# Two modulated residual layers: gated convolution, spatial gating, final RMS norm

A Trainium2 kernel in raw Bass, and a series of changes to it. Each change is traced through the code, then its result is given.

The sync engine streams 4 KiB-per-partition weight slots into the four-deep ring `raw`, and ACT and the vector engine cut each product weight into `w_hi` and `w_lo`, so that a product is three float32r matmuls accumulated in PSUM. The first norm sums squares into `ssum`, takes the power on Pool and spreads the result with a diagonal matmul. ACT then applies scale and shift in the four slots of `tmp`, and the tiles are cut into `h_hi` and `h_lo` for the PE. Layer 0 gates and convolves, layer 1 gates across the sequence, and both update `x` in place before a last norm. Engines are ordered only by counting semaphores such as `h_cut`, `hi_cut`, `consumed`, `blocks` and `sq_added`, whose thresholds are worked out from the raises made so far.

## The inputs

The reference program's inputs, by name, type and shape:

~~~text
x: float32 [1, 512, 1024]
c: float32 [1, 1024]
norm_g: float32 [2, 1024]
w_mod: float32 [2, 1024, 3072]
b_mod: float32 [2, 3072]
a_w_in: float32 [1, 1024, 8192]
a_w_conv: float32 [1, 2048, 3]
a_w_out: float32 [1, 2048, 1024]
b_w_in: float32 [1, 1024, 6144]
b_ln_g: float32 [1, 2048]
b_ln_b: float32 [1, 2048]
b_w_s: float32 [1, 8, 128, 128]
b_b_s: float32 [1, 8, 128]
b_w_out: float32 [1, 2048, 1024]
final_g: float32 [1024]
~~~

## The kernel

This version passes the check below. Parts that the changes do not touch are left out, as marked.

~~~python
from contextlib import ExitStack
import numpy as np
import concourse.bass as bass
from concourse import mybir
F32 = mybir.dt.float32
F32R = mybir.dt.float32r
ACT = mybir.ActivationFunctionType
ALU = mybir.AluOpType
P = 128
D = 1024
S = 512
E = 2048
KD = D // P
KE = E // P
NCH = S // P
HALF = S // 2
EPS = 1e-6
SLOT = 1024
RING = 4
N_RSQRT = 6
X_STEPS = KD + 2 + 1
SQ_STEPS = KD + 2 + 1
SQ_START = KD - 1
FREE = 2
WARM = (16, 10, 10)
LEAD = 3
PAIRS = KE // 2
DPAIRS = KD // 2
W_AOUT = 8 * PAIRS
W_BV = W_AOUT + 4 * DPAIRS
W_BUZ = W_BV + 16
W_BOUT = W_BUZ + 4 * PAIRS
W_END = W_BOUT + 4 * DPAIRS
Q_END = 4 * DPAIRS + 4 * PAIRS + W_END
Q_MINUS_W = Q_END - W_END
START_ORDER = ["s0", "s0", "s0", "s0", 0, "s1", "s1", 2, "s1", "s1", 1, "s2", "s2", "s2", "s2", 3, "s3", "s3", 5, "s3",
               "s3", 4, "m0", 6, "m1", 7, "m2", "m3", 8, 9, 10]
S_AT = [[q for q, what in enumerate(START_ORDER) if what == f"s{kp}"] for kp in range(4)]
CUT_ORDER = [what for what in START_ORDER if not isinstance(what, str)]
Q_START = len(START_ORDER)
A_ORDER = ["m0", 0, 1, "m1", 2, 3, "m2", 4, "m3", 5, 6, 7]
A_MOD_AT = [A_ORDER.index(f"m{k}") for k in range(4)]
A_W_AT = [A_ORDER.index(k) for k in range(8)]
A_Q0 = Q_START - len(A_ORDER)
C_NORM = 0
C_BMOD = C_NORM + 2 * KD
C_C = C_BMOD + 6 * KD
C_LNG = C_C + KD
C_LNB = C_LNG + KE
C_FG = C_LNB + KE
C_CONV = C_FG + KD
N_COL = C_CONV + 3 * KE
def build(nc, stream, xt, cols_d, wst_d, bs_d, out):
    ctx = ExitStack()
    with ctx:
        def sb(name, shape, dt=F32):
            return ctx.enter_context(nc.sbuf_tensor(name, shape, dt))
        def sem(name):
            return ctx.enter_context(nc.semaphore(name))
# ... lines 60 to 62 left out
        x = sb("x", [P, KD, S])
        h_hi = sb("h_hi", [P, KD, S], F32R)
        h_lo = sb("h_lo", [P, KD, S], F32R)
        y_hi = sb("y_hi", [P, KE, S], F32R)
        y_lo = sb("y_lo", [P, KE, S], F32R)
# ... lines 68 to 72 left out
        bs_bc = sb("bs_bc", [P, 8 * P])
        tmp = sb("tmp", [P, 4, S])
        work = sb("work", [P, 2, S])
        ssum = sb("ssum", [P, S])
        term = sb("term", [P, 2, P])
# ... lines 78 to 89 left out
        pp = [ctx.enter_context(nc.psum_tensor(f"pp{b}", [P, S], F32)) for b in range(4)]
        p_small = ctx.enter_context(nc.psum_tensor("p_small", [P, S], F32))
        p_rstd = ctx.enter_context(nc.psum_tensor("p_rstd", [P, S], F32))
        p_sv = [ctx.enter_context(nc.psum_tensor(f"p_sv{u}", [P, S], F32)) for u in range(2)]
# ... lines 94 to 103 left out
        sq_ready = sem("sq_ready")
        sq_added = sem("sq_added")
        stat_sum, var_ready, power_ready = sem("stat_sum"), sem("var_ready"), sem("power_ready")
        half_done = sem("half_done")
        diag_ready, rstd_bc = sem("diag_ready"), sem("rstd_bc")
        rstd_copied = sem("rstd_copied")
        amp_ready = sem("amp_ready")
        h_scaled = sem("h_scaled")
        h_made, h_hi_cut, h_cut = sem("h_made"), sem("h_hi_cut"), sem("h_cut")
        cg_ready, xh_used, sz_ready, bg_used = sem("cg_ready"), sem("xh_used"), sem("sz_ready"), sem("bg_used")
        y_cut = sem("y_cut")
        x_updated = sem("x_updated")
        v_gelu, v_cut = sem("v_gelu"), sem("v_cut")
        u_gelu = sem("u_gelu")
        vn_cut, sv_done, sv_used = sem("vn_cut"), sem("sv_done"), sem("sv_used")
        z_silu = sem("z_silu")
        out_ready, out_sent = sem("out_ready"), sem("out_sent")
        dve_step = sem("dve_step")
        def q_round(q):
            return 16 * (q // RING + 1)
        ALL = slice(0, S)
        halves = [slice(0, HALF), slice(HALF, S)]
        p_half = [p_rstd, p_sv[0]]
        free_at_start = {"act": [sz_ready, u_gelu, z_silu], "pe": [sv_done, blocks], "dve": [bg_used, y_cut, x_updated, v_cut]}
        block = ctx.enter_context(nc.Block())
        @block.sync
        def _(sp):
            for k in range(4):
                sp.dma_start(x[:, 2 * k:2 * k + 2, :], xt[:, 2 * k:2 * k + 2, :]).then_inc(x_in[k], 16)
            for q in range(RING):
                sp.dma_start(raw[:, q, :], stream[q, :, :]).then_inc(landed[q], 16)
            with sp.Fori(1, Q_END // RING) as r:
                for j in range(RING):
                    sp.wait_ge(consumed, RING * r + (j - RING + 1))
                    sp.dma_start(raw[:, j, :], stream[RING * r + j, :, :]).then_inc(landed[j], 16)
            for n in range(KD):
                half, k = n // DPAIRS, 2 * (n % DPAIRS)
                sp.wait_ge(out_ready, 2 * n + 2)
                at = slice(HALF * half, HALF * (half + 1))
                sp.dma_start(out[:, k:k + 2, at], x[:, k:k + 2, at]).then_inc(out_sent, 16)
            sp.wait_ge(out_sent, 16 * KD)
        @block.gpsimd
        def _(pool):
            pool.memset(ident[:, :], 0.0).then_inc(consts, 1)
            pool.memset(ones[:, :], 1.0).then_inc(consts, 1)
            pool.wait_ge(consts, 2)
            pool.affine_select(out=ident[:, :], in_=ident[:, :], compare_op=ALU.not_equal, fill=1.0, base=0,
                               pattern=[[-1, P]], channel_multiplier=1).then_inc(consts, 1)
            pool.memset(minus_half[:, :], -0.5).then_inc(consts, 1)
            pool.wait_ge(consts, 4)
            for k in range(N_RSQRT):
                pool.wait_ge(var_ready, k + 1)
                pool.tensor_tensor(small[:, 2, :], small[:, 0, :], minus_half[:, :], ALU.pow).then_inc(power_ready, 1)
                if k == 0:
                    pool.wait_ge(rstd_copied, 1)
                    for kt in range(2, KD):
                        if kt >= 4:
                            pool.wait_ge(h_cut, kt - 3)
                        pool.tensor_tensor(tmp[:, kt % 4, :], x[:, kt, :], work[:, 1, :],
                                           ALU.mult).then_inc(h_scaled, 1)
                if k in (0, 2):
                    pool.wait_ge(stat_sum, k + 1)
                    pool.memset(ssum[:, :], 0.0).then_inc(sq_added, 1)
        @block.scalar
        def _(act):
            for s in free_at_start["act"]:
                act.sem_inc(s, FREE)
            act.dma_start(cols[:, :], cols_d[:, :]).then_inc(cols_in, 16)
            def cut_hi(w, slot, land, first=False):
                act.wait_ge(landed[slot[1]], land)
                if not first:
                    act.wait_ge(blocks, 2 * w - (2 * LEAD - FREE))
                act.activation(w_hi[:, slot[0], :], raw[:, slot[1], :], ACT.Copy).then_inc(hi_cut, 1)
            def cut_hi_start(w):
                q = START_ORDER.index(w)
                cut_hi(w, (w % 4, q % 4), q_round(q), first=w < LEAD)
            def cut_hi_late(n, s):
                w = s + LEAD
                cut_hi(4 * n + w, (w % 4, w % 4), 16 * (n + Q_MINUS_W // 4 + w // 4 + 1))
            def h_pair(layer, done, kp, at):
                for k in (2 * kp, 2 * kp + 1):
                    act.wait_ge(h_scaled, done + k + 1)
                    act.activation(tmp[:, k % 4, at], tmp[:, k % 4, at], ACT.Identity,
                                   scale=amp[:, KD * layer + k:KD * layer + k + 1],
                                   bias=mod[:, 3 * KD * layer + k:3 * KD * layer + k + 1]).then_inc(h_made, 1)
                    act.wait_ge(h_made, done + k + 1)
                    act.activation(h_hi[:, k, at], tmp[:, k % 4, at], ACT.Copy).then_inc(h_hi_cut, 1)
            for k in range(KD):
                act.wait_ge(x_in[k // 2], 16)
                if k >= 4:
                    act.wait_ge(sq_added, 1 + k % 2)
                act.activation(tmp[:, k % 4, :], x[:, k, :], ACT.Square).then_inc(sq_ready, 1)
                if k == 1:
                    act.wait_ge(cols_in, 16)
                    act.activation(silu_c[:, :], cols[:, C_C:C_C + KD], ACT.Silu).then_inc(sc_ready, 1)
            for kp, before, after in ((0, [0], [2]), (1, [1], []), (2, [3], [5]), (3, [4], [6])):
                for w in before:
                    cut_hi_start(w)
                if kp == 0:
                    act.wait_ge(consts, 3)
                    act.wait_ge(power_ready, 1)
                    act.wait_ge(sq_added, SQ_START)
                    for st in range(NCH):
                        ins = act.activation(work[:, 0, P * st:P * (st + 1)], ident[:, :], ACT.Copy,
                                             scale=small[:, 2, st:st + 1])
                    ins.then_inc(diag_ready, 1)
                    act.wait_ge(h_scaled, 2)
                    act.activation(work[:, 1, :], p_rstd[:, :], ACT.Copy).then_inc(rstd_copied, 1)
                act.wait_ge(amp_ready, kp + 1)
                h_pair(0, 0, kp, ALL)
                for w in after:
                    cut_hi_start(w)
            act.dma_start(rs_bc[:, :], wst_d[:, :]).then_inc(ws_in, 16)
            act.dma_start(bs_bc[:, :], bs_d[:, :]).then_inc(bs_in, 16)
            for u in range(2):
                act.wait_ge(blocks, FREE + 9)
                act.wait_ge(h_cut, KD)
                act.activation(tmp[:, 2 + u, :], pp[u][:, :], ACT.Copy).then_inc(cg_ready, 1)
            cut_hi_start(7)
            cut_hi_start(8)
            for u in range(2):
                act.wait_ge(blocks, FREE + 10 + u + 1)
                act.activation(tmp[:, u, :], p_sv[u][:, :], ACT.Silu).then_inc(sz_ready, 1)
            cut_hi_start(9)
            cut_hi_start(10)
            with act.Fori(1, PAIRS) as i:
                for s in range(8):
                    q = A_Q0 + A_W_AT[s]
                    cut_hi(8 * i + (s + LEAD), ((s + LEAD) % 4, q % 4), 48 * i + q_round(q))
                    if s == 2:
                        act.wait_ge(y_cut, 2 * i + FREE)
                        for u in range(2):
                            act.wait_ge(blocks, 16 * i + (FREE + 2 + u + 1))
                            act.activation(tmp[:, 2 + u, :], pp[u][:, :], ACT.Copy).then_inc(cg_ready, 1)
                    if s == 6:
                        for u in range(2):
                            act.wait_ge(blocks, 16 * i + (FREE + 10 + u + 1))
                            act.activation(tmp[:, u, :], pp[u][:, :], ACT.Silu).then_inc(sz_ready, 1)
            def square_x(layer, j):
                for u in range(2):
                    act.wait_ge(x_updated, 2 * j + (X_STEPS * layer + FREE + u + 2))
                    act.wait_ge(sq_added, 2 * j + (SQ_START + SQ_STEPS * layer + 1))
                    act.activation(tmp[:, 2 + u, :], x[:, bass.ds(2 * j + u, 1), :], ACT.Square).then_inc(sq_ready, 1)
            def square_half(layer, half):
                for u in range(2):
                    act.wait_ge(x_updated, X_STEPS * layer + FREE + 1 + 6 + 2 * half + u + 1)
                    if half == 1:
                        act.wait_ge(sq_added, SQ_START + SQ_STEPS * layer + 1 + 6 + 2)
                    act.activation(work[:, 1, HALF * u:HALF * (u + 1)], x[:, 6 + u, halves[half]],
                                   ACT.Square).then_inc(sq_ready, 1)
            act.wait_ge(ws_in, 16)
            act.activation(ws_hi[:, :], rs_bc[:, :], ACT.Copy).then_inc(ws_hi_cut, 1)
            act.wait_ge(consts, 3)
            act.activation(ones_r[:, :], ones[:, :], ACT.Copy).then_inc(ws_hi_cut, 1)
            with act.Fori(0, DPAIRS - 1) as j:
                for s in range(4):
                    cut_hi_late(j + W_AOUT // 4, s)
                square_x(0, j)
            act.wait_ge(rs_summed, 1)
            for n in range(2):
                act.activation(rs_bc[:, n * S:(n + 1) * S], p_sv[n][:, :], ACT.Copy).then_inc(sv_used, 1)
            last = W_AOUT // 4 + DPAIRS - 1
            cut_hi_late(last, 0)
            square_half(0, 0)
            for s in range(1, 4):
                cut_hi_late(last, s)
            h_pair(1, KD, 0, halves[0])
            h_pair(1, KD, 1, halves[0])
            square_half(0, 1)
# ... lines 273 to 277 left out
            def v_gelus(c, sts, wait):
                for st in sts:
                    act.wait_ge(*wait(st))
                    act.activation(tmp[:, st, :], pp[st][:, :], ACT.Gelu).then_inc(v_gelu, 1)
            act.wait_ge(h_cut, 3 * KD)
            v_gelus(0, (0, 1), lambda st: (half_done, 3))
            for s in range(1, 4):
# ... lines 285 to 291 left out
            with act.Fori(0, PAIRS) as i:
                for s in range(4):
                    cut_hi_late(i + W_BUZ // 4, s)
                    if s == 2:
                        act.wait_ge(v_cut, 16 + FREE)
                        act.wait_ge(y_cut, 2 * i + (KE + FREE))
                        for u in range(2):
                            act.wait_ge(blocks, 8 * i + (FREE + 2 * W_BUZ + 2 + u + 1))
                            act.activation(tmp[:, 2 + u, :], pp[u][:, :], ACT.Gelu).then_inc(u_gelu, 1)
                for u in range(2):
                    act.wait_ge(blocks, 8 * i + (FREE + 2 * W_BUZ + 6 + u + 1))
                    act.activation(tmp[:, u, :], pp[2 + u][:, :], ACT.Silu).then_inc(z_silu, 1)
            with act.Fori(0, DPAIRS - 1) as j:
                for s in range(4):
                    cut_hi_late(j + W_BOUT // 4, s)
                square_x(1, j)
            cut_hi_late(W_BOUT // 4 + DPAIRS - 1, 0)
            square_half(1, 0)
            square_half(1, 1)
        @block.tensor
        def _(pe):
            for s in free_at_start["pe"]:
                pe.sem_inc(s, FREE)
            def unit(out, stationary, rhs_hi, rhs_lo, kts, first, last):
                for n, kt in enumerate(kts):
                    hi, lo = stationary(n)
                    pe.matmul(out, hi, rhs_hi(kt), start=first and n == 0, stop=False)
                    pe.matmul(out, hi, rhs_lo(kt), start=False, stop=False)
                    mm = pe.matmul(out, lo, rhs_hi(kt), start=False, stop=last and n == len(kts) - 1)
                return mm
            def weights(ring, u, width=256):
                return lambda n: tuple(a[:, ring, width * n + P * u:width * n + P * (u + 1)] for a in (w_hi, w_lo))
            def rows(a, at=ALL):
                return lambda kt: a[:, kt, at]
            def mod_columns(pairs, used):
                pe.wait_ge(consumed, used)
                for col, parts in pairs:
                    for n, part in enumerate(parts):
                        mm = pe.matmul(p_small[:, col:col + 1], part, ones[:, 0:1], start=n == 0,
                                       stop=n == len(parts) - 1)
                mm.then_inc(acc_used, 1)
            def group_columns(n, used):
                mod_columns([(2 * n + t, [acc[:, n, P * t:P * (t + 1)]]) for t in range(2)], used)
            def half_sums(half, added):
                pe.wait_ge(sq_added, added)
                for st in range(2):
                    at = slice(HALF * half + P * st, HALF * half + P * (st + 1))
                    mm = pe.matmul(p_half[half][:, st:st + 1], ssum[:, at], ones[:, 0:1], start=True, stop=True)
                mm.then_inc(stat_sum, 1)
            def broadcast(out, n, at):
                pe.wait_ge(diag_ready, n)
                pe.matmul(out, ones[:, :], work[:, 0, at], start=True, stop=True).then_inc(rstd_bc, 1)
            def start_columns(kp):
                mod_columns([(4 * kp + t, [acc[:, kp % 2, P * t:P * (t + 1)]]) for t in range(4)], S_AT[kp][3] + 1)
            def keep_clock(n):
                for _ in range(n):
                    pe.matmul(pp[3][:, 0:P], ones[:, :], ones[:, :], start=True, stop=True)
            pe.wait_ge(consts, 3)
            pe.wait_ge(sq_ready, 2)
            keep_clock(WARM[0])
            pe.wait_ge(sq_added, SQ_START)
            for st in range(NCH):
                mm = pe.matmul(p_rstd[:, st:st + 1], ssum[:, P * st:P * (st + 1)], ones[:, 0:1], start=True, stop=True)
            mm.then_inc(stat_sum, 1)
            keep_clock(WARM[1])
            broadcast(p_rstd[:, :], 1, ALL)
            start_columns(0)
            keep_clock(WARM[2])
            for kp in range(4):
                w = (0, 1, 3, 4)[kp]
                pe.wait_ge(consumed, START_ORDER.index(w) + 1)
                for n in range(2):
                    k = 2 * kp + n
                    pe.wait_ge(h_cut, k + 1)
                    for b in range(2):
                        for u in range(2):
# ... lines 368 to 411 left out
            def out_slot(layer, w0, j, s):
                pe.wait_ge(consumed, 4 * j + (w0 + s + Q_MINUS_W + 1))
                pe.wait_ge(y_cut, KE * layer + 4 * (s + 1) + FREE)
            def out_product(layer, w0, j):
                for s in range(4):
                    out_slot(layer, w0, j, s)
                    for u in range(2):
                        if s == 0:
                            pe.wait_ge(x_updated, 2 * j + (X_STEPS * layer + FREE + u))
                        unit(pp[u][:, :], weights(s, u), rows(y_hi), rows(y_lo), range(4 * s, 4 * s + 4), s == 0,
                             s == 3).then_inc(blocks, 1)
# ... lines 423 to 452 left out
            def v_tile(st, s, n):
                kt = 2 * s + n
                left_hi, left_lo = (a[:, kt, P * st:P * (st + 1)] for a in (h_hi, h_lo))
                right_hi, right_lo = (a[:, s, S * n:S * (n + 1)] for a in (w_hi, w_lo))
                pe.matmul(pp[st][:, :], left_hi, right_hi, start=kt == 0, stop=False)
                pe.matmul(pp[st][:, :], left_hi, right_lo, start=False, stop=False)
                return pe.matmul(pp[st][:, :], left_lo, right_hi, start=False, stop=kt == KD - 1)
            for half in range(2):
# ... lines 461 to 464 left out
                for s in range(4):
                    pe.wait_ge(consumed, W_BV + s + Q_MINUS_W + 1)
                    for n in range(2):
                        pe.wait_ge(h_cut, KD * (1 + half) + 2 * s + n + 1)
                        for st in (2 * half, 2 * half + 1):
                            mm = v_tile(st, s, n)
# ... lines 471 to 519 left out
        def _(dve):
# ... lines 521 to 523 left out
            def step(ins):
                ins.then_inc(dve_step, 1)
                at[0] = at[0] + 1
                return at[0]
            def after(n):
                dve.wait_ge(dve_step, n)
            def loop(start, end, steps, body):
                base = at[0]
                with dve.Fori(start, end) as i:
                    at[0] = i * steps + (base - start * steps)
                    body(i)
                at[0] = base + (end - start) * steps
            def f32(ap):
                return ap.bitcast(F32)
            def cut_lo(n, slot):
                dve.wait_ge(hi_cut, n)
                dve.tensor_tensor(w_lo[:, slot[0], :], raw[:, slot[1], :], f32(w_hi[:, slot[0], :]),
                                  ALU.subtract).then_inc(consumed, 1)
            def cut_lo_start(w):
                cut_lo(CUT_ORDER.index(w) + 1, (w % 4, START_ORDER.index(w) % 4))
            def cut_lo_late(n, s):
                w = s + LEAD
                cut_lo(4 * n + (w + 1), (w % 4, w % 4))
            start_at = [0]
            def start_tile(kp, kt):
                q, n = S_AT[kp][kt // 2], kt % 2
                a, w = acc[:, kp % 2, :], raw[:, q % 4, S * n:S * (n + 1)]
                if n == 0:
                    dve.wait_ge(landed[q % 4], q_round(q))
                    if kt:
                        dve.wait_ge(consumed, S_AT[kp][kt // 2 - 1] + 1)
                else:
                    after(start_at[0])
# ... lines 557 to 565 left out
            def start_tiles(kp, *kts):
                for kt in kts:
                    start_tile(kp, kt)
            def mod_slot(rq, land, half, buf, used, wait_acc=None):
                dve.wait_ge(landed[rq], land)
# ... lines 571 to 574 left out
                for n in range(4):
                    kt = 4 * half + n
                    w = raw[:, rq, 256 * n:256 * (n + 1)]
                    a = acc[:, buf, 0:256]
                    if kt == 0:
                        ins = dve.tensor_scalar(a, w, silu_c[:, kt:kt + 1], None, ALU.mult)
                    else:
                        if n:
                            after(at[0])
                        ins = dve.scalar_tensor_tensor(out=a, in0=w, scalar=silu_c[:, kt:kt + 1], in1=a,
                                                       op0=ALU.mult, op1=ALU.add)
                    if n < 3:
                        step(ins)
                    else:
                        ins.then_inc(consumed, 1)
            def add_squares(layer, n, src, where):
                dve.wait_ge(sq_ready, n + (KD + (SQ_STEPS - 1) * layer))
                dve.wait_ge(sq_added, n + (SQ_START + SQ_STEPS * layer))
                dve.tensor_tensor(ssum[:, where], ssum[:, where], src, ALU.add).then_inc(sq_added, 1)
            def rsqrt(k, src, scale, n):
                dve.tensor_scalar(small[:, 0, 0:n], src, scale, EPS, ALU.mult, ALU.add).then_inc(var_ready, 1)
            def diagonals(k, n, first):
                dve.wait_ge(power_ready, k)
                for st in range(n):
                    ins = dve.tensor_scalar(work[:, 0, P * (first + st):P * (first + st + 1)], ident[:, :],
                                            small[:, 2, st:st + 1], None, ALU.mult)
                    if st < n - 1:
                        step(ins)
                ins.then_inc(diag_ready, 1)
            def scale_pair(done, kp, rstd, where):
                for k in (2 * kp, 2 * kp + 1):
                    scale_tile(k, rstd, where)
            def scale_tile(k, rstd, where):
                dve.tensor_tensor(tmp[:, k % 4, where], x[:, k, where], rstd, ALU.mult).then_inc(h_scaled, 1)
            def cut_h_pair(done, kp, where):
                for k in (2 * kp, 2 * kp + 1):
                    cut_h_tile(done, k, where)
            def cut_h_tile(done, k, where):
                dve.wait_ge(h_hi_cut, done + k + 1)
                dve.tensor_tensor(h_lo[:, k, where], tmp[:, k % 4, where], f32(h_hi[:, k, where]),
                                  ALU.subtract).then_inc(h_cut, 1)
            sums = (ssum[:, :], work[:, 0, :])
            for k in range(2, KD):
                dve.wait_ge(sq_ready, k + 1)
                if k >= 4:
                    dve.wait_ge(sq_added, k - 3)
                dve.tensor_tensor(sums[k % 2], sums[k % 2] if k >= 4 else tmp[:, k % 2, :], tmp[:, k % 4, :],
                                  ALU.add).then_inc(sq_added, 1)
            dve.wait_ge(sc_ready, 1)
            start_tiles(0, 0)
            dve.wait_ge(sq_added, KD - 2)
            dve.tensor_tensor(ssum[:, :], ssum[:, :], work[:, 0, :], ALU.add).then_inc(sq_added, 1)
            start_tiles(0, 1, 2)
            dve.wait_ge(stat_sum, 1)
            rsqrt(1, p_rstd[:, 0:NCH], 1.0 / D, NCH)
            start_tiles(0, 3, 4, 5, 6, 7)
            cut_lo_start(0)
            dve.wait_ge(rstd_bc, 1)
            scale_pair(0, 0, p_rstd[:, :], ALL)
            for kp in range(4):
                if kp:
                    cut_lo_start((0, 1, 3, 4)[kp])
                dve.wait_ge(acc_used, kp + 1)
                k = 2 * kp
                n = step(dve.scalar_tensor_tensor(out=amp[:, k:k + 2], in0=p_small[:, 4 * kp:4 * kp + 2], scalar=1.0,
                                                  in1=cols[:, C_BMOD + KD + k:C_BMOD + KD + k + 2],
                                                  op0=ALU.add, op1=ALU.add))
                m = step(dve.tensor_tensor(mod[:, k:k + 2], p_small[:, 4 * kp + 2:4 * kp + 4],
                                           cols[:, C_BMOD + k:C_BMOD + k + 2], ALU.add))
                after(m)
                dve.tensor_tensor(amp[:, k:k + 2], amp[:, k:k + 2], cols[:, C_NORM + k:C_NORM + k + 2],
                                  ALU.mult).then_inc(amp_ready, 1)
                if kp < 3:
                    start_tiles(kp + 1, 0, 1)
                cut_h_tile(0, 2 * kp, ALL)
                if kp < 3:
                    start_tiles(kp + 1, 2, 3)
                cut_h_tile(0, 2 * kp + 1, ALL)
                if kp % 2 == 0:
                    cut_lo_start((2, 5)[kp // 2])
                if kp < 3:
                    start_tiles(kp + 1, 4, 5, 6, 7)
            def group_slot(i, k):
                if isinstance(i, int):
                    q = START_ORDER.index(f"m{k}")
                    mod_slot(q % 4, q_round(q), k % 2, k // 2, q, 4 if k % 2 == 0 else None)
                else:
                    q = A_Q0 + A_MOD_AT[k]
                    mod_slot(q % 4, 48 * i + q_round(q), k % 2, k // 2, 12 * i + q,
                             2 * i + (3 + k // 2) if k % 2 == 0 else None)
            def convolve(i, u, n, t):
                w = cols[:, bass.ds(2 * i + (C_CONV + KE * t + u), 1)]
                if t == 1:
                    dve.wait_ge(xh_used, 2 * i + (u + 1))
                    return step(dve.tensor_scalar(work[:, u, :], tmp[:, 2 + u, :], w, None, ALU.mult))
                after(n)
                to, fro = ((1, S), (0, S - 1)) if t == 0 else ((0, S - 1), (1, S))
                return step(dve.scalar_tensor_tensor(out=work[:, u, to[0]:to[1]], in0=tmp[:, 2 + u, fro[0]:fro[1]],
                                                     scalar=w, in1=work[:, u, to[0]:to[1]],
                                                     op0=ALU.mult, op1=ALU.add))
            def layer_a(i):
                first = isinstance(i, int)
                def cut(s):
                    if first:
                        cut_lo_start(s + LEAD)
                    else:
                        q = A_Q0 + A_W_AT[s]
                        cut_lo(8 * i + (s + LEAD + 1), ((s + LEAD) % 4, q % 4))
# ... lines 683 to 694 left out
                for u in range(2):
                    dve.wait_ge(cg_ready, 2 * i + (u + 1))
                    dve.wait_ge(blocks, 16 * i + (FREE + (10 if first else 6 + u + 1)))
                    dve.tensor_tensor(tmp[:, 2 + u, :], tmp[:, 2 + u, :], pp[2 + u][:, :],
                                      ALU.mult).then_inc(xh_used, 1)
                cut(4)
                n = [convolve(i, u, None, 1) for u in range(2)]
# ... lines 702 to 708 left out
                for u in range(2):
                    after(n[u])
                    dve.wait_ge(sz_ready, 2 * i + (FREE + u + 1))
                    n[u] = step(dve.tensor_tensor(work[:, u, :], work[:, u, :], tmp[:, u, :], ALU.mult))
                cut(7)
                for u in range(2):
                    after(n[u])
                    dve.wait_ge(blocks, 16 * i + (FREE + 14 + u + 1))
                    dve.tensor_tensor(work[:, u, :], work[:, u, :], pp[2 + u][:, :], ALU.mult).then_inc(bg_used, 1)
                cut_y(i, bg_used, 2 * i + FREE)
                dve.wait_ge(acc_used, 2 * i + 6)
                step(dve.tensor_tensor(mod[:, bass.ds(4 * i + 16, 4)], p_small[:, 0:4],
                                       cols[:, bass.ds(4 * i + (C_BMOD + 16), 4)], ALU.add))
            def cut_y(i, made, base):
                n = []
                for u in range(2):
                    dve.wait_ge(made, base + (u + 1))
                    n.append(step(dve.tensor_scalar(y_hi[:, bass.ds(2 * i + u, 1), :], work[:, u, :], 1.0, None,
                                                    ALU.mult)))
                for u in range(2):
                    after(n[u])
                    dve.tensor_tensor(y_lo[:, bass.ds(2 * i + u, 1), :], work[:, u, :],
                                      f32(y_hi[:, bass.ds(2 * i + u, 1), :]), ALU.subtract).then_inc(y_cut, 1)
            layer_a(0)
            loop(1, PAIRS, 4 * 3 + 3 * 2 + 2 + 2 + 1, layer_a)
            def gate(layer, k):
                c = 3 * KD * layer + 2 * KD
                return mod[:, bass.ds(k + c, 1)] if not isinstance(k, int) else mod[:, c + k:c + k + 1]
            def update_x(layer, j):
                for u in range(2):
                    w = (W_AOUT, W_BOUT)[layer]
                    dve.wait_ge(blocks, 8 * j + (FREE + 2 * w + 6 + u + 1))
                    xa = x[:, bass.ds(2 * j + u, 1), :]
                    dve.scalar_tensor_tensor(out=xa, in0=pp[u][:, :], scalar=gate(layer, 2 * j + u), in1=xa,
                                             op0=ALU.mult, op1=ALU.add).then_inc(x_updated, 1)
                for u in range(2):
                    add_squares(layer, 2 * j + (u + 1), tmp[:, 2 + u, :], ALL)
            def update_half(layer, half):
                w = (W_AOUT, W_BOUT)[layer]
                for u in range(2):
                    if half == 0:
                        dve.wait_ge(half_done, 3 * layer + 1)
                    else:
                        dve.wait_ge(blocks, 8 * (DPAIRS - 1) + FREE + 2 * w + 6 + u + 1)
                    xa = x[:, 6 + u, halves[half]]
                    dve.scalar_tensor_tensor(out=xa, in0=pp[2 * half + u][:, 0:HALF], scalar=gate(layer, 6 + u), in1=xa,
                                             op0=ALU.mult, op1=ALU.add).then_inc(x_updated, 1)
            def add_half(layer, half):
                for u in range(2):
                    add_squares(layer, 6 + 2 * half + u + 1, work[:, 1, HALF * u:HALF * (u + 1)],
                                halves[half])
            def start_rstd(k, half):
                dve.wait_ge(stat_sum, k if k < 4 else k - 1)
                rsqrt(k, p_half[half][:, 0:2], 1.0 / D, 2)
            dve.wait_ge(ws_hi_cut, 1)
            dve.tensor_tensor(ws_lo[:, :], rs_bc[:, :], f32(ws_hi[:, :]), ALU.subtract).then_inc(ws_cut, 1)
            after(at[0])
            dve.scalar_tensor_tensor(
                out=amp[:, KD:2 * KD], in0=mod[:, 4 * KD:5 * KD], scalar=1.0,
                in1=cols[:, C_NORM + KD:C_NORM + 2 * KD], op0=ALU.add, op1=ALU.mult).then_inc(x_updated, 1)
            with dve.Fori(0, DPAIRS - 1) as j:
                for s in range(4):
# ... lines 771 to 786 left out
            update_half(0, 1)
            dve.wait_ge(h_cut, KD + 2)
            scale_pair(KD, 2, half0, halves[0])
            cut_h_pair(KD, 1, halves[0])
            cut_lo_late(W_BV // 4, 0)
            add_half(0, 1)
            dve.wait_ge(h_cut, KD + 4)
            scale_pair(KD, 3, half0, halves[0])
            cut_h_pair(KD, 2, halves[0])
# ... lines 796 to 801 left out
            for kp in range(4):
                cut_h_pair(2 * KD, kp, halves[1])
                if kp < 2:
                    dve.wait_ge(h_cut, 2 * KD + 2 * kp + 2)
                    scale_pair(2 * KD, kp + 2, half1, halves[1])
            def v_parts(c, sts):
                n = {}
                for st in sts:
                    dve.wait_ge(v_gelu, 4 * c + (st + 1))
                    step(dve.bn_stats(bstat[:, st, bass.ds(c, 1), :], tmp[:, st, :]))
                    n[st] = step(dve.tensor_scalar(y_hi[:, bass.ds(4 * c, 4), P * st:P * (st + 1)],
                                                   tmp[:, st, :].rearrange("p (m e) -> p m e", e=P), 1.0, None,
                                                   ALU.mult))
                    if st > sts[0]:
                        v_low(c, st - 1, n)
                v_low(c, sts[-1], n)
            def v_low(c, st, n):
                after(n[st])
                dve.tensor_tensor(y_lo[:, bass.ds(4 * c, 4), P * st:P * (st + 1)],
                                  tmp[:, st, :].rearrange("p (m e) -> p m e", e=P),
                                  f32(y_hi[:, bass.ds(4 * c, 4), P * st:P * (st + 1)]),
                                  ALU.subtract).then_inc(v_cut, 1)
            def layer_b_v(c):
                for s in range(4):
                    cut_lo_late(c + W_BV // 4, s)
                v_parts(c, range(NCH))
# ... lines 828 to 841 left out
            def layer_b_uz(i):
# ... lines 843 to 858 left out
                for st in range(NCH):
                    after(k[st])
                    dve.scalar_tensor_tensor(out=vn_lo[:, :, P * st:P * (st + 1)], in0=vt[:, :, st, :],
                                             scalar=ln_rstd[:, st:st + 1],
                                             in1=f32(vn_hi[:, :, P * st:P * (st + 1)]),
                                             op0=ALU.mult, op1=ALU.subtract).then_inc(vn_cut, 1)
                n = []
                for u in range(2):
# ... lines 867 to 872 left out
                for u in range(2):
# ... lines 874 to 876 left out
                    dve.scalar_tensor_tensor(out=work[:, u, :].rearrange("p (b e) -> p b e", e=P),
                                             in0=p_sv[u][:, :].rearrange("p (b e) -> p b e", e=P),
                                             scalar=cols[:, bass.ds(2 * i + (C_LNG + u), 1)], in1=tb,
                                             op0=ALU.mult, op1=ALU.add).then_inc(sv_used, 1)
                n = []
                for u in range(2):
# ... lines 883 to 898 left out
            for half in range(2):
# ... lines 900 to 904 left out
                for k in range(KD):
                    xa = x[:, k, halves[half]]
                    dve.scalar_tensor_tensor(out=xa, in0=xa, scalar=cols[:, C_FG + k:C_FG + k + 1],
                                             in1=p_half[half][:, 0:HALF], op0=ALU.mult,
                                             op1=ALU.mult).then_inc(out_ready, 1)
def _slot(w, row, col, n_tiles, width):
    part = w[row:row + n_tiles * P, col:col + width].reshape(n_tiles, P, width)
    return part.transpose(1, 0, 2).reshape(P, n_tiles * width)
def _stream(w_mod, a_in, a_out, b_in, b_out):
    def mod_group(g, half):
        return _slot(w_mod[g // 12], 512 * half, 256 * (g % 12), 4, 256)
# ... lines 916 to 931 left out
    def start_slot(kp, j):
        parts = [_slot(w_mod[0], 256 * j, col + 256 * kp, 2, 256).reshape(P, 2, 256) for col in (D, 0)]
        return np.concatenate(parts, axis=2).reshape(P, SLOT)
    def from_order(order, i, base):
        for n, what in enumerate(order):
            if not isinstance(what, str):
                yield w[base + what]
            elif what[0] == "s":
                yield start_slot(int(what[1]), order[:n].count(what))
            else:
                k = int(what[1])
                yield mod_group(8 + 2 * i + k // 2, k % 2)
# ... lines 944 to 948 left out
def kernel(x, c, norm_g, w_mod, b_mod, a_w_in, a_w_conv, a_w_out, b_w_in, b_ln_g, b_ln_b, b_w_s, b_b_s, b_w_out,
# ... lines 950 to 964 left out
    args = [nc.dram_tensor(f"in_{n}", v.shape, F32, kind="ExternalInput").ap() for n, v in arrays.items()]
    out = nc.dram_tensor("out_t", (P, KD, S), F32, kind="ExternalOutput").ap()
# ... lines 967 to 970 left out
~~~

## The check

Each version is built for the chip and then run in the instruction-level simulator with its race detector on. The run must end, and the outputs must be finite and agree with the reference within bounds. A version can fail by a data race (a PSUM bank conflict among them), a semaphore race, a deadlock, NaN or inf, wrong values, a read of memory that it has not written, or a refusal by the build. The simulator fills memory that was never written with NaN and refuses most reads of bytes that still belong to an earlier tile.

## Change 1, to the kernel above

This one passes the check and is taken as given; later changes start from it.

~~~diff
--- before.py
+++ after.py
@@ -22,7 +22,7 @@
 SQ_STEPS = KD + 2 + 1
 SQ_START = KD - 1
 FREE = 2
-WARM = (16, 10, 10)
+WARM = (16, 14, 8)
 LEAD = 3
 PAIRS = KE // 2
 DPAIRS = KD // 2
@@ -156,11 +156,19 @@
                 pool.tensor_tensor(small[:, 2, :], small[:, 0, :], minus_half[:, :], ALU.pow).then_inc(power_ready, 1)
                 if k == 0:
                     pool.wait_ge(rstd_copied, 1)
-                    for kt in range(2, KD):
-                        if kt >= 4:
-                            pool.wait_ge(h_cut, kt - 3)
-                        pool.tensor_tensor(tmp[:, kt % 4, :], x[:, kt, :], work[:, 1, :],
-                                           ALU.mult).then_inc(h_scaled, 1)
+                    for kp in range(1, DPAIRS + 2):
+                        if kp > 1:
+                            kt = 2 * kp - 3
+                            pool.wait_ge(h_hi_cut, kt + 1)
+                            pool.wait_ge(h_cut, kt)
+                            pool.tensor_tensor(h_lo[:, kt, :], tmp[:, kt % 4, :], h_hi[:, kt, :].bitcast(F32),
+                                               ALU.subtract).then_inc(h_cut, 1)
+                        for kt in (2 * kp, 2 * kp + 1):
+                            if kt < KD:
+                                if kt >= 4:
+                                    pool.wait_ge(h_cut, kt - 3)
+                                pool.tensor_tensor(tmp[:, kt % 4, :], x[:, kt, :], work[:, 1, :],
+                                                   ALU.mult).then_inc(h_scaled, 1)
                 if k in (0, 2):
                     pool.wait_ge(stat_sum, k + 1)
                     pool.memset(ssum[:, :], 0.0).then_inc(sq_added, 1)
@@ -197,8 +205,6 @@
                     act.wait_ge(cols_in, 16)
                     act.activation(silu_c[:, :], cols[:, C_C:C_C + KD], ACT.Silu).then_inc(sc_ready, 1)
             for kp, before, after in ((0, [0], [2]), (1, [1], []), (2, [3], [5]), (3, [4], [6])):
-                for w in before:
-                    cut_hi_start(w)
                 if kp == 0:
                     act.wait_ge(consts, 3)
                     act.wait_ge(power_ready, 1)
@@ -207,8 +213,12 @@
                         ins = act.activation(work[:, 0, P * st:P * (st + 1)], ident[:, :], ACT.Copy,
                                              scale=small[:, 2, st:st + 1])
                     ins.then_inc(diag_ready, 1)
+                    cut_hi_start(0)
                     act.wait_ge(h_scaled, 2)
                     act.activation(work[:, 1, :], p_rstd[:, :], ACT.Copy).then_inc(rstd_copied, 1)
+                if kp:
+                    for w in before:
+                        cut_hi_start(w)
                 act.wait_ge(amp_ready, kp + 1)
                 h_pair(0, 0, kp, ALL)
                 for w in after:
@@ -628,7 +638,6 @@
             dve.wait_ge(stat_sum, 1)
             rsqrt(1, p_rstd[:, 0:NCH], 1.0 / D, NCH)
             start_tiles(0, 3, 4, 5, 6, 7)
-            cut_lo_start(0)
             dve.wait_ge(rstd_bc, 1)
             scale_pair(0, 0, p_rstd[:, :], ALL)
             for kp in range(4):
@@ -644,12 +653,13 @@
                 after(m)
                 dve.tensor_tensor(amp[:, k:k + 2], amp[:, k:k + 2], cols[:, C_NORM + k:C_NORM + k + 2],
                                   ALU.mult).then_inc(amp_ready, 1)
+                if kp == 0:
+                    cut_lo_start(0)
                 if kp < 3:
                     start_tiles(kp + 1, 0, 1)
                 cut_h_tile(0, 2 * kp, ALL)
                 if kp < 3:
                     start_tiles(kp + 1, 2, 3)
-                cut_h_tile(0, 2 * kp + 1, ALL)
                 if kp % 2 == 0:
                     cut_lo_start((2, 5)[kp // 2])
                 if kp < 3:
~~~

## Change 2, on top of change 1

~~~diff
--- before.py
+++ after.py
@@ -19,7 +19,8 @@
 RING = 4
 N_RSQRT = 6
 X_STEPS = KD + 2 + 1
-SQ_STEPS = KD + 2 + 1
+SQUARES = KD + 2
+SQ_STEPS = 1 + 6 + 2
 SQ_START = KD - 1
 FREE = 2
 WARM = (16, 14, 8)
@@ -123,6 +124,10 @@
             return 16 * (q // RING + 1)
         ALL = slice(0, S)
         halves = [slice(0, HALF), slice(HALF, S)]
+        def last_bank(layer, half):
+            return 2 * ((layer + 1 + half) % 2)
+        def v_bank(st):
+            return pp[(st + 2) % 4]
         p_half = [p_rstd, p_sv[0]]
         free_at_start = {"act": [sz_ready, u_gelu, z_silu], "pe": [sv_done, blocks], "dve": [bg_used, y_cut, x_updated, v_cut]}
         block = ctx.enter_context(nc.Block())
@@ -189,7 +194,9 @@
                 w = s + LEAD
                 cut_hi(4 * n + w, (w % 4, w % 4), 16 * (n + Q_MINUS_W // 4 + w // 4 + 1))
             def h_pair(layer, done, kp, at):
-                for k in (2 * kp, 2 * kp + 1):
+                h_tiles(layer, done, (2 * kp, 2 * kp + 1), at)
+            def h_tiles(layer, done, tiles, at):
+                for k in tiles:
                     act.wait_ge(h_scaled, done + k + 1)
                     act.activation(tmp[:, k % 4, at], tmp[:, k % 4, at], ACT.Identity,
                                    scale=amp[:, KD * layer + k:KD * layer + k + 1],
~~~

The change adds `SQUARES`, `last_bank` and `v_bank`, sets `SQ_STEPS` to 9, and splits `h_tiles` out of `h_pair`. Two things are to be checked: whether the layer 1 waits on `sq_added` and `sq_ready` built from `SQ_STEPS` match the increments made in layer 0, and whether `h_pair` through `h_tiles` issues the same tiles with the same `h_scaled`, `h_made` and `h_hi_cut` counts.

ACT raises `sq_ready` once per `ACT.Square`: 8 times in the first norm, 6 in the three trips of `square_x(0, j)`, and twice each in `square_half(0, 0)` and `square_half(0, 1)`. Layer 0 ends at 18. `add_squares` waits for `n + (KD + (SQ_STEPS - 1) * layer)`, which at layer 1 and `n` = 1 is now 1 + 8 + 8 = 17, while the square it needs is raise 19. Its `sq_added` wait is 1 + 7 + 9 = 17, and the first norm's 7 adds, Pool's first memset and layer 0's 10 adds already make 18, so that wait cannot hold the add either.

`square_x(1, 0)` writes `tmp[:, 2, :]` only after `x_updated` reaches 11 + 2 + 2 = 15, one of the two raises that `update_x(1, 0)` makes. The vector engine makes both raises and goes straight to the add that reads `tmp[:, 2, :]`. No wait places this read behind ACT's write.

`h_pair` passes `(2 * kp, 2 * kp + 1)` to `h_tiles`, whose waits and raises keep their values. The fault is the unordered read of `tmp`, a data race.

Verdict: it fails with a data race.

Result: the version failed with a data race.

~~~text
RaceCondition: Single-core race (core 0)
READ(tmp) without proper synchronization with prior op WRITE(tmp) which is Activation instruction #295, but this READ is only synchronized with Activation instructions through #294.
Prior Instruction I-815 : ACT Activation out=[dt.float32@tmp_set+1024:[[2048, 128], [1, 512]]] in=[dt.float32@x_set:R[Activation_tmp_813][[4096, 128], [1, 512]], 0, 1, 0] func=ActivationFunctionType.Square  update:S[sq_ready]++1
Current Instruction I-3609 : DVE TensorTensor wait:S[sq_added]>=R[DVE_tmp_3605] out=[dt.float32@ssum_set:[[512, 128], [1, 512]]] in=[dt.float32@ssum_set:[[512, 128], [1, 512]], dt.float32@tmp_set+1024:[[2048, 128], [1, 512]]] op=AluOpType.add  update:S[sq_added]++1
~~~

## Change 3, on top of change 1

~~~diff
--- before.py
+++ after.py
@@ -165,8 +165,6 @@
                                                ALU.subtract).then_inc(h_cut, 1)
                         for kt in (2 * kp, 2 * kp + 1):
                             if kt < KD:
-                                if kt >= 4:
-                                    pool.wait_ge(h_cut, kt - 3)
                                 pool.tensor_tensor(tmp[:, kt % 4, :], x[:, kt, :], work[:, 1, :],
                                                    ALU.mult).then_inc(h_scaled, 1)
                 if k in (0, 2):
~~~

The change removes Pool's wait on `h_cut` before it scales tiles 4 to 7 into `tmp`. Two things are to be checked: whether the vector engine's read of an even tile's `tmp` slot is ordered before Pool's overwrite by the waits that remain, and whether Pool's own `h_lo` subtraction has read an odd tile's slot before Pool writes that slot again.

Ahead of tile 4, Pool's queue holds its cut of tile 1, behind `pool.wait_ge(h_cut, kt)` with `kt` = 1. Pool's first raise stands behind that wait, so count 1 is the vector engine's `cut_h_tile` of tile 0, which has read slot 0 of `tmp`. Ahead of tile 6, the cut of tile 3 waits for 3. Pool has offered only one raise by then, so two come from the vector engine, tiles 0 and 2. Slots 0 and 2 stay ordered.

The subtraction of tile 1 reads `tmp[:, kt % 4, :]`, slot 1. Behind it Pool multiplies tile 4 into slot 0 and tile 5 into 5 % 4 = slot 1. The subtraction's completion shows in its own raise of `h_cut`, and no wait or drain is left between the two. Tiles 3 and 7 repeat the pattern in slot 3 one pass later.

By the Trainium skill's GPSIMD page, each Q7 core serves its own 16 partitions in order, so by that page's account slot 1 is read before it is overwritten on a chip. The check's ordering rule is broken: a data race on `tmp`.

Verdict: it fails with a data race.

Result: the version failed with a data race.

~~~text
RaceCondition: Single-core race (core 0)
WRITE(tmp) without proper synchronization with prior op READ(tmp) which is Pool instruction #13, but this WRITE is only synchronized with Pool instructions through #10.
Prior Instruction I-139 :  PL TensorTensor wait:S[h_cut]>=1 out=[dt.float32r@h_lo_set+512:[[4096, 128], [1, 512]]] in=[dt.float32@tmp_set+512:[[2048, 128], [1, 512]], dt.float32@h_hi_set+512:[[4096, 128], [1, 512]]] op=AluOpType.subtract  update:S[h_cut]++1
Current Instruction I-141 :  PL TensorTensor out=[dt.float32@tmp_set+512:[[2048, 128], [1, 512]]] in=[dt.float32@x_set+2560:[[4096, 128], [1, 512]], dt.float32@work_set+512:[[1024, 128], [1, 512]]] op=AluOpType.mult  update:S[h_scaled]++1
~~~

## Change 4, on top of change 1

~~~diff
--- before.py
+++ after.py
@@ -205,6 +205,8 @@
                     act.wait_ge(cols_in, 16)
                     act.activation(silu_c[:, :], cols[:, C_C:C_C + KD], ACT.Silu).then_inc(sc_ready, 1)
             for kp, before, after in ((0, [0], [2]), (1, [1], []), (2, [3], [5]), (3, [4], [6])):
+                for w in before:
+                    cut_hi_start(w)
                 if kp == 0:
                     act.wait_ge(consts, 3)
                     act.wait_ge(power_ready, 1)
~~~

The change puts the loop over `before` back at the top of each `kp` pass while keeping the later `cut_hi_start` calls. Two things are to be checked: whether each `hi_cut` count that `cut_lo` waits for still stands for the weight it names, and whether every write of a `w_hi` slot is ordered against that slot's readers and finds its own weight in `raw`.

`CUT_ORDER` begins 0, 2, 1, and `cut_lo_start` waits for `hi_cut` at `CUT_ORDER.index(w) + 1`, so count 2 has to mean weight 2. ACT now raises for weight 0, weight 0 again, then weight 2. Count 2 is reached by the repeat, and `cut_lo_start(2)` may read `w_hi[:, 2, :]` before ACT writes it.

In pass 0 the loop over `before` writes `w_hi[:, 0, :]` from ring slot 0. After the four diagonals, `cut_hi_start(0)` writes the same slot. Weight 0 is below `LEAD`, so `first` is true and the only wait of the second cut is `landed[0]` at 32, already met by the first. Between them stand waits on `consts`, `power_ready` at 1 and `sq_added` at 7. None follows the first cut's raise, since the vector engine's first wait on `hi_cut` comes after the work that feeds them.

The second write of `w_hi` slot 0 is therefore unordered against the first. It is met before the shifted count, because `cut_lo_start(2)` stands behind `cut_h_tile` of tile 0, which needs an `h_hi_cut` raise that ACT makes later. The version has a data race.

Verdict: it fails with a data race.

Result: the version failed with a data race.

~~~text
RaceCondition: Single-core race (core 0)
WRITE(w_hi) without proper synchronization with prior op WRITE(w_hi) which is Activation instruction #11, but this WRITE is only synchronized with Activation instructions through #10.
Prior Instruction I-200 : ACT Activation wait:S[landed0]>=32 out=[dt.float32r@w_hi_set:[[4096, 128], [1, 1024]]] in=[dt.float32@raw_set:[[4096, 128], [1, 1024]], 0, 1, 0] func=ActivationFunctionType.Copy  update:S[hi_cut]++1
Current Instruction I-209 : ACT Activation wait:S[landed0]>=32 out=[dt.float32r@w_hi_set:[[4096, 128], [1, 1024]]] in=[dt.float32@raw_set:[[4096, 128], [1, 1024]], 0, 1, 0] func=ActivationFunctionType.Copy  update:S[hi_cut]++1
~~~
